# A change to a kernel

A Trainium2 kernel in Tile. Each change is traced through the code before it is run; then its result is given, and at the end why.

## The inputs

From the reference program:

~~~python
D_MODEL = 1024
BATCH = 1
SEQ = 2048
DEPTH = 1
HEAD_DIM = 64
A_HEADS = 4
A_VDIM = 2 * HEAD_DIM
B_HEADS = 8
B_KV_HEADS = 2
B_GROUP = B_HEADS // B_KV_HEADS
IDX_HEADS = 8
IDX_DIM = 64
TOPK_MAX = 256
N_BUCKETS = 32
MAX_DISTANCE = 128
D_FF = 2816
CONV_W = 3
Q_BLOCK = 128
EPS = 1e-6
MIX_WIDTH = A_HEADS * A_VDIM + B_HEADS * HEAD_DIM
IN_SIZES = (A_HEADS * 2 * HEAD_DIM, A_HEADS * 2 * HEAD_DIM, A_HEADS * A_VDIM,
            B_HEADS * HEAD_DIM, B_KV_HEADS * HEAD_DIM, B_KV_HEADS * HEAD_DIM,
            IDX_HEADS * IDX_DIM, IDX_DIM, IDX_HEADS)
IN_COLS = sum(IN_SIZES)
kernel_name = 'hybrid_diffattn_dsa_convffn_block'
_drawn_inputs = setup_inputs
def setup_inputs(seed: int = 0) -> dict:
    key = jax.random.key(seed)
    ks = jax.random.split(key, 24)
    f32 = jnp.float32
    def nrm(k, shape, s):
        return jax.random.normal(k, shape, f32) * s
    L = DEPTH
    return {
        'x': nrm(ks[0], (BATCH, SEQ, D_MODEL), 1.0),
        'c': nrm(ks[1], (BATCH, D_MODEL), 1.0),
        'w_ada': nrm(ks[2], (L, D_MODEL, 6 * D_MODEL), 0.5 * D_MODEL ** -0.5),
        'b_ada': nrm(ks[3], (L, 6 * D_MODEL), 0.01),
        'g_attn': 1.0 + nrm(ks[4], (L, D_MODEL), 0.01),
        'w_in': nrm(ks[5], (L, D_MODEL, IN_COLS), D_MODEL ** -0.5),
        'q_norm_a': 1.0 + nrm(ks[6], (L, HEAD_DIM), 0.01),
        'k_norm_a': 1.0 + nrm(ks[7], (L, HEAD_DIM), 0.01),
        'q_norm_b': 1.0 + nrm(ks[8], (L, HEAD_DIM), 0.01),
        'k_norm_b': 1.0 + nrm(ks[9], (L, HEAD_DIM), 0.01),
        'lam_vecs': nrm(ks[10], (L, 4, HEAD_DIM), 0.1),
        'subln_a': 1.0 + nrm(ks[11], (L, A_VDIM), 0.01),
        'w_out': nrm(ks[12], (L, MIX_WIDTH, D_MODEL), MIX_WIDTH ** -0.5),
        'g_ffn': 1.0 + nrm(ks[13], (L, D_MODEL), 0.01),
        'w_up': nrm(ks[14], (L, D_MODEL, 2 * D_FF), D_MODEL ** -0.5),
        'conv_w': nrm(ks[15], (L, CONV_W, 2 * D_FF), CONV_W ** -0.5),
        'conv_b': nrm(ks[16], (L, 2 * D_FF), 0.01),
        'w_down': nrm(ks[17], (L, D_FF, D_MODEL), D_FF ** -0.5),
        'rel_bias': nrm(ks[18], (N_BUCKETS, A_HEADS + B_HEADS), 0.5),
    }
def setup_inputs(seed=0):
    import zlib
    import numpy as np
    out = dict(_drawn_inputs(seed))
    spreads = {}
    factors = {'b_ada': 4.817,
     'g_attn': 8.0,
     'q_norm_a': 8.0,
     'k_norm_a': 8.0,
     'q_norm_b': 8.0,
     'k_norm_b': 8.0,
     'lam_vecs': 6.337,
     'subln_a': 8.0,
     'g_ffn': 8.0,
     'conv_b': 8.0,
     'rel_bias': 3.213}
    for name, (base, spread) in spreads.items():
        noise = np.random.default_rng([zlib.crc32(name.encode()), seed]).standard_normal(out[name].shape)
        drawn = base * np.exp(spread * noise) if base else spread * noise
        out[name] = __import__('jax').numpy.asarray(drawn.astype(out[name].dtype))
    for name, factor in factors.items():
        out[name] = (out[name] * factor).astype(out[name].dtype)
    return out
~~~

## The kernel

This version passes the check below. Parts that the changes do not touch are left out, as marked.

~~~python
import itertools
import math
from contextlib import ExitStack
import numpy as np
import concourse.bass as bass
import concourse.tile as tile
from concourse import mybir
from concourse._compat import with_exitstack
from concourse.masks import make_identity
F32 = mybir.dt.float32
F16 = mybir.dt.float16
BF16 = mybir.dt.bfloat16
I32 = mybir.dt.int32
AF = mybir.ActivationFunctionType
ALU = mybir.AluOpType
AX = mybir.AxisListType
PSUM = bass.MemoryType.PSUM
DRAM = bass.MemoryType.DRAM
P = 128
T = 2048
D = 1024
KD = D // P
TT = 512
NT = T // TT
NB = T // P
FF = 2816
NFC = FF // P
IN_COLS = 2888
TOPK = 256
EPS = 1e-6
NEG = -1e30
NEGS = -1e38
BIG = 2.0 ** 100
LAM0 = 0.8 - 0.6 * math.exp(-0.3 * 0)
EXPM = 0x7F800000
GROUPS = [
# ... lines 37 to 39 left out
    ("bm", [(2048, 256), (2816, 72)]),
    ("av", [(1024, 512)]),
    ("iq", [(2304, 512)]),
]
FK = [1, 1, 1, 1.2, 1, 1]
OA, OB = .5, 1
E0 = [0, .1, .1, 1, 0, .5, 0, .4, .7, .7, 1]
PRI0, PRA0, PRB0 = 0, 0, 0
PRI, PRA, PRB = 0, 0, 0
EV = 0
RESTN = 4 + 13 * 9 + 37 + 11 * 5
SMALL = 6
SHORT = 8
ORDER = [4, 5, 3, 0, 1, 2]
NE = 4
BUFS = dict(r2k=7, sq=2, wst=4, k4=4, big=4, ring=10, nb=5, q=4, qi=2, ki=2, hl=3, pT=4, f2k=8, g=12, wu=3, mask=2)
ATT0 = dict(big=6, ring=4, nb=5, q=4, ki=1, hl=3, pT=3)
N0 = 100
R_REST = 0.75
R_FIRST = 0.2
RUNS = [(0, 2), (2, 2), (4, 4), (8, 4), (12, 2), (14, 2)]
IW = [(0, .5), (0, .5), (.5, 1.8), (2, 2.8), (3, 3.8), (4, 4.8)]
def bucket_starts():
    n = np.arange(1, 512, dtype=np.float32)
    large = 16 + (np.log(n / np.float32(16)) / np.float32(math.log(8.0)) * np.float32(16)).astype(np.int32)
    large = np.minimum(large, 31)
    return [int(n[np.argmax((large >= b) & (n >= 16))]) for b in range(17, 32)]
@with_exitstack
def block_kernel(ctx: ExitStack, tc, x, c, w_ada, b_ada, g_attn, w_in, q_norm_a, k_norm_a, q_norm_b, k_norm_b,
                 lam_vecs, subln_a, w_out, g_ffn, w_up, conv_w, conv_b, w_down, rel_bias, out, dbg=None, stop=None):
    nc = tc.nc
    dbg = dbg or {}
    x2, out2 = x[0], out[0]
    V, S, G, PE = nc.vector, nc.scalar, nc.gpsimd, nc.tensor
    GE = G
    consts = ctx.enter_context(tc.tile_pool(name="consts", bufs=1))
    small = ctx.enter_context(tc.tile_pool(name="small", bufs=SMALL))
    dram = ctx.enter_context(tc.tile_pool(name="dram", bufs=1, space=DRAM))
    def mm_ps(name="mm", w=512):
        return psum.tile([P, 512], F32, name=name, tag="mm", bufs=PSB["mm"])[:, :w]
    def tp_ps(name="tp"):
        tag = "tp" if "tp" in PSB else "mm"
        return psum.tile([P, 512], F32, name=name, tag=tag, bufs=PSB[tag])
    idf = consts.tile([P, P], F32, name="idf")
    make_identity(nc, idf)
    ones_b = consts.tile([P, P], BF16, name="ones_b")
    V.memset(ones_b, 1.0)
    mhalf = consts.tile([P, 8], F32, name="mhalf")
    V.memset(mhalf, -0.5)
    def column(name, n=1):
        return consts.tile([P, n], F32, name=name)
    def stiny(name, n=1, dt=F32):
        return small.tile([P, n], dt, name=name)
    def pow2_floor(out_, in_):
        V.tensor_scalar(out_.bitcast(I32), in_.bitcast(I32), EXPM, None, op0=ALU.bitwise_and)
    def pow2_inv(out_, in_, e):
        V.tensor_scalar(out_.bitcast(I32), in_.bitcast(I32), -1.0, float((254 + e) << 23), op0=ALU.mult, op1=ALU.add)
    def all_max(pool, out_, in_):
        m = pool.tile([P, P], F32, name="am_b", bufs=2)
        V.tensor_copy(m, in_.to_broadcast([P, P]))
        pm = tp_ps("am")
        PE.transpose(pm[:, :P], m, idf)
        V.tensor_reduce(out_, pm[:, :P], op=ALU.max, axis=AX.X, apply_absolute_value=True)
    def woven(*gens):
        live = [[g_, 0.0, float(w_)] for g_, w_ in gens]
        while live:
            e = min(live, key=lambda a: a[1] / a[2])
            try:
                y_ = next(e[0])
                e[1] += y_
                yield y_
            except StopIteration:
                live.remove(e)
    def until_none(g_):
        for y_ in g_:
            if y_ is None:
                return
            yield y_
    def sooner(n_, g_):
        while True:
            with tc.high_priority(n_):
                y_ = next(g_, False)
            if y_ is False:
                return
            yield y_
    def weave(*gens):
        for _ in woven(*gens):
            pass
    def pipeline(units):
# ... lines 129 to 131 left out
        while True:
            if not done:
                u = next(it, None)
                done = u is None
                if not done:
                    hist.insert(0, list(u))
            if done:
                hist.insert(0, [])
            hist = hist[:4]
            live = [u_[i] for i, u_ in enumerate(hist) if i < len(u_)][::-1]
            if not live:
                return
            while live:
# ... lines 145 to 149 left out
    convT = consts.tile([P, 4, 44], F32, name="convT")
    gvec = consts.tile([P, 64], F32, name="gvec")
    gaT, gfT, baT = gvec[:, 0:8], gvec[:, 8:16], gvec[:, 16:64]
    sc = column("sc", 8)
    ones = consts.tile([P, P], F32, name="ones")
    V.memset(ones, 1.0)
    def vec_setup(pool):
        rows = pool.tile([88, P], F32, name="rows", tag="rows", bufs=1)[0:72]
# ... lines 158 to 164 left out
        cT = pool.tile([P, 8], F32, name="cT")
        V.tensor_copy(cT, pt[:, 0:8])
        th = pool.tile([P, 8], F32, name="sc_th")
# ... lines 168 to 170 left out
    def conv_setup(pool):
        for half in range(2):
            crow = pool.tile([88, P], F32, name="crow", tag="rows", bufs=1)
            for jj in range(2):
                j = 2 * half + jj
                src = conv_w[0, j] if j < 3 else conv_b[0]
                keep(nc.sync.dma_start(crow[44 * jj:44 * jj + 44], src.rearrange("(n p) -> n p", p=P)))
            pt = tp_ps()
            PE.transpose(pt[:, :88], crow, idf[:88, :88])
            V.tensor_copy(convT[:, 2 * half:2 * half + 2, :].rearrange("p a b -> p (a b)"), pt[:, :88])
            yield 0.5
    modT = consts.tile([P, 48], F32, name="modT")
    rows_of = {}
    keep = tc.keep_in_program_order
    anchor = {}
    def set_anchor(bi):
        anchor[bi.ins.engine] = bi.ins
    def hold(bi):
        tc.add_manual_dep(bi.ins, anchor0[bi.ins.engine].name,
                          mybir.DependencyInfo(mybir.DependencyClass.NoSync, mybir.DependencyReason.DATA), reason="order")
    pacing = False
    def pace(bi):
        if pacing and bi.ins.engine in anchor:
            tc.add_manual_dep(bi.ins, anchor[bi.ins.engine].name,
                              mybir.DependencyInfo(mybir.DependencyClass.NoSync, mybir.DependencyReason.DATA), reason="order")
    def ada_load(pool, g, kk):
        if g < 2 and kk == 0:
            wt = pool.tile([P, 2, D], F32, name="wst", tag="wp", bufs=2)
        else:
            wt = pool.tile([P, 2, D], F32, name="wst", bufs=BUFS["wst"])
        nc.sync.dma_start(wt, w_ada[0, kk * P:(kk + 2) * P, g * D:(g + 1) * D].rearrange("(k p) n -> p k n", p=P))
        return wt
    def ada_column(g, pm):
        V.tensor_tensor(modT[:, g * 8:(g + 1) * 8], pm[:, :8], baT[:, g * 8:(g + 1) * 8], op=ALU.add)
    def ada(pool, g):
        acc = pool.tile([P, D], F32, name="ada_acc", tag={1: "wp", 2: "row", 5: "row"}.get(g, "acc"), bufs=2 if g == 1 else 1)
        row = g in (2, 5)
        if row:
            V.memset(acc, 0.0)
            nc.sync.dma_start(acc[0:1], b_ada[0:1, g * D:(g + 1) * D])
        for kk in range(0, 8, 2):
            wt = ada_load(pool, g, kk)
            for k in range(2):
                s = sc[:, kk + k:kk + k + 1]
                if kk + k == 0 and not row:
                    V.tensor_scalar(acc, wt[:, k], s, None, op0=ALU.mult)
                else:
                    V.scalar_tensor_tensor(acc, wt[:, k], s, acc, op0=ALU.mult, op1=ALU.add)
            yield 1
        for _ in range(8 if g > 2 else 0):
            yield 1
        if row:
            for h in range(2):
                hs = slice(h * 512, (h + 1) * 512)
                pm = mm_ps()
                PE.matmul(pm, ones, acc[:, hs], start=True, stop=True)
                V.tensor_copy(acc[:, hs], pm)
            rows_of[g] = acc
            return
        pm = tp_ps()
        for j in range(8):
            PE.matmul(pm[:, j:j + 1], acc[:, j * P:(j + 1) * P], ones[:, 0:1], start=True, stop=True)
        ada_column(g, pm)
    def h_scale(pool, name, gT, g0):
# ... lines 235 to 251 left out
    def w_load(pool, src):
        nk = src.shape[0] // P // 2
        tiles = []
        for i in range(2):
            tiles.append(pool.tile([P, nk, src.shape[1]], F32, name="wst", bufs=BUFS["wst"]))
            nc.sync.dma_start(tiles[i], src[i * nk * P:(i + 1) * nk * P].rearrange("(k p) n -> p k n", p=P))
        return tiles
    def scale_of(mx, s, inv):
        V.tensor_scalar(mx, mx, 1e-30, None, op0=ALU.max)
        e = stiny("prep_e", 1, I32)
        V.tensor_scalar(e, mx.bitcast(I32), 23, None, op0=ALU.logical_shift_right)
        V.tensor_scalar(e, e, -1.0, 409.0, op0=ALU.mult, op1=ALU.add)
        V.tensor_scalar(s.bitcast(I32), e, 1, 23, op0=ALU.logical_shift_right, op1=ALU.logical_shift_left)
        pow2_inv(inv, s, 0)
    def prep(pool, tiles, dst, w, inv, s_out=None, n2_out=None, done=None, held=False, gain=None):
        nk = tiles[0].shape[1]
        step = max(1, 1024 // w)
        pn = psum.tile([P, 512], F32, name="pn", tag="pn", bufs=2)
        prev = None
        pieces = [(i, k0, min(nk, k0 + step)) for i in range(len(tiles)) for k0 in range(0, nk, step)]
        ss = None if n2_out is not None else stiny("prep_ss", 8)
        def sums():
            sq, i, k0, k1 = prev
            for k in range(k0, k1):
                PE.matmul(pn[:, :w], ones_b, sq[:, k - k0], start=(i + k == 0), stop=(i == 1 and k == nk - 1))
        for n_, (i, k0, k1) in enumerate(pieces):
            src = tiles[i][:, k0:k1, :w]
            if gain is not None:
                for k in range(k1 - k0):
                    pace(GE.tensor_tensor(src[:, k], src[:, k], gain, op=ALU.mult))
            sq = pool.tile([P, step, w], BF16, name="prep_sq", tag="sq", bufs=BUFS["sq"])
            q_ = S.activation(sq[:, :k1 - k0], src, AF.Square, accum_out=None if ss is None else ss[:, n_:n_ + 1])
            if held:
                hold(q_)
                held = False
            else:
                pace(q_)
            if ss is None:
                if prev:
                    sums()
                prev = (sq, i, k0, k1)
            yield 1
        yield 1
        mx = n2_out if n2_out is not None else stiny("prep_mx")
        if ss is None:
            sums()
            V.tensor_reduce(mx, pn[:, :w], op=ALU.max, axis=AX.X)
        else:
            PE.matmul(pn[:, :len(pieces)], ones, ss[:, :len(pieces)], start=True, stop=True)
            V.tensor_reduce(mx, pn[:, :len(pieces)], op=ALU.add, axis=AX.X)
        s = s_out if s_out is not None else stiny("prep_s")
        scale_of(mx, s, inv)
        for i, k0, k1 in pieces:
            hi, lo = dst(i)(0), dst(i)(1)
            if len(hi.shape) == 4:
                for c_ in range(k0, k1):
                    src = tiles[i][:, :, c_ * P:(c_ + 1) * P]
                    pace(S.activation(hi[:, :, c_], src, AF.Copy, scale=s))
                    pace(V.scalar_tensor_tensor(lo[:, :, c_], src, s, hi[:, :, c_], op0=ALU.mult, op1=ALU.subtract))
            else:
                src = tiles[i][:, k0:k1, :w]
                pace(S.activation(hi[:, k0:k1], src, AF.Copy, scale=s))
                pace(V.scalar_tensor_tensor(lo[:, k0:k1], src, s, hi[:, k0:k1], op0=ALU.mult, op1=ALU.subtract))
            if done and k1 == nk:
                done(i)
            yield 1
    def rms_rows(xt, n, xn, junk):
        ss = stiny("h_ss", 8)
        for b in range(n):
            S.activation(junk, xt[b], AF.Square, accum_out=ss[:, b:b + 1])
        V.tensor_scalar(ss[:, 0:n], ss[:, 0:n], 1.0 / D, EPS, op0=ALU.mult, op1=ALU.add)
        G.tensor_tensor(ss[:, 4:4 + n], ss[:, 0:n], mhalf[:, 0:n], op=ALU.pow)
        for b in range(n):
            V.tensor_scalar(xn[b], xt[b], ss[:, 4 + b:5 + b], None, op0=ALU.mult)
    def h_chunk(pool, xn, k, gp, sp, hT, c0, tag, bufs):
        pt = tp_ps()
        n = len(xn) * P
        for b, x_ in enumerate(xn):
            PE.transpose(pt[:, b * P:(b + 1) * P], x_[:, k * P:(k + 1) * P], idf)
        hf = pool.tile([P, TT], F32, name="h_f", tag=tag, bufs=bufs)
        a = S.activation(hf[:, :n], pt[:, :n], AF.Identity, scale=gp[:, k:k + 1], bias=sp[:, k:k + 1])
        V.tensor_copy(hT[:, 0, k, c0:c0 + n], hf[:, :n])
        b = V.tensor_tensor(hT[:, 1, k, c0:c0 + n], hf[:, :n], hT[:, 0, k, c0:c0 + n], op=ALU.subtract)
        return a, b
    def acc3(ps, a, b, nk, k0=0, first=True, last=True):
        for k in range(k0, k0 + nk):
            PE.matmul(ps, a(0, k), b(0, k), start=(first and k == k0), stop=False)
            PE.matmul(ps, a(0, k), b(1, k), start=False, stop=False)
            PE.matmul(ps, a(1, k), b(0, k), start=False, stop=(last and k == k0 + nk - 1))
    def split(hi, lo, src, scale):
        S.activation(hi, src, AF.Copy, scale=scale)
        V.scalar_tensor_tensor(lo, src, scale, hi, op0=ALU.mult, op1=ALU.subtract)
    VS = 2.0 ** -14
    QS = 2.0 ** 12
    PB = 14
    inv_in = column("inv_in", 6)
    eps_in = column("eps_in", 6)
    def gain(pool, name, qg, kg):
        t = pool.tile([P, 2], F32, name=name + "_t")
# ... lines 351 to 365 left out
    ka_s = [dram.tile([P, 4, 4, 256], F16, name=f"ka_s{t}") for t in range(NT)]
    va_s = [dram.tile([P, 4, 4, 256], F16, name=f"va_s{t}") for t in range(NT)]
    kb_s = [dram.tile([P, 2, 4, 256], F16, name=f"kb_s{t}") for t in range(NT)]
    vb_s = [dram.tile([P, 2, 4, 128], F16, name=f"vb_s{t}") for t in range(NT)]
    ki_s = [dram.tile([P, 4, 256], F16, name=f"ki_s{t}") for t in range(NT)]
    qa_s = [dram.tile([P, 2048], F16, name=f"qa_s{b}") for b in range(NB)]
    qb_s = [dram.tile([P, 1024], F16, name=f"qb_s{b}") for b in range(NB)]
    qi_s = [dram.tile([P, 4, 1024], F16, name=f"qi_s{t}") for t in range(NT)]
    ot_s = [dram.tile([P, KD, 4, 2, P], F16, name=f"ot_s{t}") for t in range(NT)]
    iw_all = consts.tile([P, NB, 8], F32, name="iw_all")
    def width(g):
        return sum(n for _, n in GROUPS[g][1])
    def w_in_load(pool, g):
        tiles = [pool.tile([P, 4, 512], F32, name="win", bufs=2) for _ in range(2)]
        for i in range(2):
            o = 0
            for c0, n in GROUPS[g][1]:
                nc.sync.dma_start(tiles[i][:, :, o:o + n],
                                  w_in[0, i * 512:(i + 1) * 512, c0:c0 + n].rearrange("(k p) n -> p k n", p=P))
                o += n
        return tiles
    def w_in_first(pool, g, wg, tiles):
        w = width(g)
        sg = stiny("sg")
        yield from prep(pool, tiles, lambda i: lambda hl: wg[:, hl, 4 * i:4 * i + 4, :w], w, inv_in[:, g:g + 1],
                        s_out=sg, held=(g == ORDER[1]))
        ee = eps_in[:, g:g + 1]
        V.tensor_scalar(ee, sg, sHa, None, op0=ALU.mult)
        V.tensor_tensor(ee, ee, ee, op=ALU.mult)
        V.tensor_scalar(ee, ee, EPS, None, op0=ALU.mult)
    def head_norm(pool, ps, g, nh, out_, rep=1):
        sq = pool.tile([P, 512], F32, name="hn_sq", tag="h_f", bufs=2)
        S.activation(sq[:, :nh * 64], ps[:, :nh * 64], AF.Square)
        t = stiny("hn_t", 8)
        V.tensor_reduce(t[:, :nh], sq[:, :nh * 64].rearrange("p (h d) -> p h d", d=64), op=ALU.add, axis=AX.X)
        V.tensor_scalar(t[:, :nh], t[:, :nh], 1.0 / 64, eps_in[:, g:g + 1], op0=ALU.mult, op1=ALU.add)
        r = stiny("hn_r", 8)
        G.tensor_tensor(r[:, :nh], t[:, :nh], mhalf[:, :nh], op=ALU.pow)
        src = ps[:, :nh * 64].rearrange("p (h d) -> p h d", d=64)
        if rep == 2:
            V.tensor_tensor(out_, src[:, :, None, :].to_broadcast([P, nh, 2, 64]),
                            r[:, :nh, None, None].to_broadcast([P, nh, 2, 64]), op=ALU.mult)
        else:
            V.tensor_tensor(out_, src, r[:, :nh, None].to_broadcast([P, nh, 64]), op=ALU.mult)
    bt = {}
    def proj_unit(pool, t, g, b, wg, hT):
        name, w, blk = GROUPS[g][0], width(g), 4 * t + b
        d = {}
        def mm():
            ps = mm_ps(w=w)
            acc3(ps, lambda hl, k: hT[:, hl, k, b * P:(b + 1) * P], lambda hl, k: w_at(wg, hl, k, slice(0, w)), KD)
            if name == "av":
                va = pool.tile([P, 4, 2, P], F16, name="p_va", tag="r2k", bufs=BUFS["r2k"])
                split(va[:, :, 0, :], va[:, :, 1, :], ps.rearrange("p (h e) -> p h e", h=4), VS)
                nc.sync.dma_start(va_s[t][:, :, b], va.rearrange("p h l e -> p h (l e)"))
            elif name == "aq":
                d["qn"] = pool.tile([P, 8, 2, 64], F32, name="qn", tag="k4", bufs=BUFS["k4"])
                head_norm(pool, ps, g, 8, d["qn"], rep=2)
            elif name in ("ak", "bq"):
                d["qn"] = pool.tile([P, 8, 64], F32, name="kn", tag="kn", bufs=2)
                head_norm(pool, ps, g, 8, d["qn"])
            else:
                qn = d["qn"] = pool.tile([P, 3, 2, 64], F32, name="bn", tag="kn", bufs=2)
                V.tensor_copy(qn[:, 2], ps[:, None, 256:320].to_broadcast([P, 2, 64]))
                V.tensor_copy(iw_all[:, blk], ps[:, 320:328])
                if b == 0:
                    bt["v"] = pool.tile([P, 2, 4, 128], F16, name="p_vb", tag="r2k", bufs=BUFS["r2k"])
                    bt["k"] = pool.tile([P, 2, 4, 256], F16, name="p_kb", tag="k4", bufs=BUFS["k4"])
                    bt["i"] = pool.tile([P, 4, 256], F16, name="p_ki", tag="r2k", bufs=BUFS["r2k"])
# ... lines 435 to 441 left out
        def post():
            qn = d.get("qn")
            if name == "aq":
                for half in range(2):
                    qa = pool.tile([P, 4, 2, P], F16, name="p_qa", tag="r2k", bufs=BUFS["r2k"])
# ... lines 447 to 451 left out
            elif name in ("ak", "bq"):
# ... lines 453 to 455 left out
                kt = pool.tile([P, 4, 2, P], F16, name="p_kt", tag="r2k", bufs=BUFS["r2k"])
# ... lines 457 to 464 left out
            elif name == "bm":
                pt = tp_ps()
                for j in range(3):
                    PE.transpose(pt[:, j * P:(j + 1) * P], qn[:, j].rearrange("p r d -> p (r d)"), idf)
                kb, ki = d["k"][:, :, b], d["i"][:, b]
                split(kb[:, :, 0:P], kb[:, :, P:2 * P], pt[:, 0:256].rearrange("p (g q) -> p g q", g=2), gb_c)
                split(ki[:, 0:128], ki[:, 128:256], pt[:, 256:384], VS)
                if b == 3:
                    nc.sync.dma_start(kb_s[t], d["k"])
# ... lines 474 to 476 left out
    def iq_unit(pool, t, pr, wg, hT):
        def mm():
            ps = mm_ps()
            acc3(ps, lambda hl, k: w_at(wg, hl, k, slice(pr * P, (pr + 1) * P)), lambda hl, k: hT[:, hl, k, :], KD)
            qi = pool.tile([P, 4, 2, P], F16, name="p_qi", tag="r2k", bufs=BUFS["r2k"])
            for r in range(2):
                rs = slice(r * 64, r * 64 + 64)
                split(qi[rs, :, r, :], qi[64 - r * 64:128 - r * 64, :, r, :],
                      ps[rs].rearrange("p (b q) -> p b q", b=4), VS)
            nc.sync.dma_start(qi_s[t][:, :, 2 * pr * P:2 * pr * P + 2 * P], qi.rearrange("p b h q -> p b (h q)"))
            yield 5
        return [mm()]
    hTs = {}
    hT_s = {t: dram.tile([P, 2, KD, TT], F16, name=f"hT_s{t}") for t in (0, NT - 1)}
    def h_tile(pool, t, old=None):
        hTs.pop(old, None)
        hTs[t] = pool.tile([P, 2, KD, TT], F16, name="hT", bufs=3)
        if old is not None:
            nc.sync.dma_start(hTs[t], hT_s[t])
    def h_units(pool, t):
        h_tile(pool, t)
        for b0 in (0, 2):
            xt = []
            for b in range(4 * t + b0, 4 * t + b0 + 2):
                xt.append(pool.tile([P, D], F32, name="xt", tag="k4", bufs=BUFS["k4"]))
                nc.sync.dma_start(xt[-1], x2[b * P:(b + 1) * P])
            yield xt
            def one(k):
                if k == 0:
                    junk = pool.tile([P, D], BF16, name="junk", tag="kn", bufs=2)
                    rms_rows(xt, 2, xt, junk)
                    yield 0.5
                for bi in h_chunk(pool, xt, k, gpa, spa, hTs[t], b0 * P, "h_f", 2):
                    set_anchor(bi)
                yield 0.3
            for k in range(KD):
                yield [one(k)]
    def w_at(wg, hl, k, cols):
        return wg[k // 4][:, hl, k % 4, cols] if isinstance(wg, list) else wg[:, hl, k, cols]
    def proj_unit_of(pool, t, g, b, wg):
        return iq_unit(pool, t, b, wg, hTs[t]) if g == 5 else proj_unit(pool, t, g, b, wg, hTs[t])
    def wg_tile(pool):
        return pool.tile([P, 2, KD, 512], F16, name="wg", bufs=2)
    def first_units(pool, pool2, wg):
        def unit(n_, t, b):
            return proj_unit_of(pool, t, ORDER[n_], b, wgs[n_])
        def tile_(n_, t):
            for b in range(4):
                yield unit(n_, t, b)
        def prepare(n_):
            wgs[n_] = wg_tile(pool)
            yield [w_in_first(pool2, ORDER[n_], wgs[n_], tiles.pop(n_))]
            if n_ + 1 < 6:
                tiles[n_ + 1] = w_in_load(pool2, ORDER[n_ + 1])
        wgs = {0: wg}
        tiles = {1: w_in_load(pool2, ORDER[1])}
        for t in range(NT):
            hu = h_units(pool, t + 1) if t + 1 < NT else None
            for b in range(4):
                if hu and b in (0, 2):
                    next(hu)
                yield unit(0, t, b)
                if (t, b) == (0, 3):
                    nc.sync.dma_start(hT_s[0], hTs[0])
                    yield from prepare(1)
                if hu and b in (1, 3):
                    for _ in range(KD):
                        yield next(hu)
            if t == NT - 2:
                yield None
        hTs.pop(0)
        nc.sync.dma_start(hT_s[NT - 1], hTs[NT - 1])
        order = list(range(NT))
        for n_ in range(1, 4):
            order.reverse()
            for t in order:
                yield from tile_(n_, t)
                if t == order[0]:
                    yield from prepare(n_ + 1)
                    h_tile(pool, order[-1], t)
        yield from tile_(4, 0)
        yield from tile_(4, 1)
        yield from prepare(5)
        if EV == 1:
            yield from tile_(4, 2)
        if EV == 2:
            yield from tile_(4, 2)
            yield from tile_(5, 0)
            h_tile(pool, NT - 1, 0)
            yield None
        yield None
        if EV < 2:
            yield from tile_(5, 0)
            h_tile(pool, NT - 1, 0)
            yield None
        for n_, t in (((5, 1), (4, 2), (5, 2), (4, 3), (5, 3)) if not EV else ((5, 1), (5, 2), (4, 3), (5, 3))):
            yield from tile_(n_, t)
    wo_s = dram.tile([P, 2, KD, 2, 512], F16, name="wo_s")
    wu_s = [dram.tile([P, 4, 2, KD, P], F16, name=f"wu_s{g}") for g in range(11)]
    wd_s = [dram.tile([P, NFC, 2, 512], F16, name=f"wd_s{h}") for h in range(2)]
    inv_wo, inv_wu, inv_wd = column("inv_wo", 2), column("inv_wu", 11), column("inv_wd", 11)
    n2_wu = column("n2_wu", 11)
    def prep_rest(pool, todo):
        def to_dram(tiles, shape, view, dram_of, w, **kw):
            out_ = {}
            def dst(i):
                if i not in out_:
                    out_[i] = pool.tile(shape, F16, name="wp", bufs=2)
                return lambda hl: view(out_[i], hl)
            return prep(pool, tiles, dst, w, done=lambda i: dram_of(i, out_[i]), **kw)
        def wo_load(g):
            return w_load(pool, w_out[0, :, g * 512:(g + 1) * 512])
        def wo_(g, tiles):
            return to_dram(tiles, [P, 4, 2, 512], lambda o, hl: o[:, :, hl],
                           lambda i, o: nc.sync.dma_start(wo_s[:, g, 4 * i:4 * i + 4], o), 512,
                           inv=inv_wo[:, g:g + 1], held=(g == 0), gain=rows_of[2][:, g * 512:(g + 1) * 512])
        def wu_load(g):
            return w_load(pool, w_up[0, :, g * 512:(g + 1) * 512])
        def wu_(g, tiles):
            return to_dram(tiles, [P, 4, 2, 4, P], lambda o, hl: o[:, :, hl].rearrange("p c k n -> p k c n"),
                           lambda i, o: nc.sync.dma_start(wu_s[g][:, :, :, 4 * i:4 * i + 4], o), 512,
                           inv=inv_wu[:, g:g + 1], n2_out=n2_wu[:, g:g + 1])
        def wd_load(g):
            t = pool.tile([P, 2, D], F32, name="wst", bufs=BUFS["wst"])
            nc.sync.dma_start(t, w_down[0, 2 * g * P:2 * (g + 1) * P].rearrange("(k p) n -> p k n", p=P))
            return [t]
        def wd_(g, tiles):
            def out_(i, o):
                for h in range(2):
                    nc.sync.dma_start(wd_s[h][:, 2 * g:2 * g + 2], o[:, :, :, h * 512:(h + 1) * 512])
            return to_dram(tiles, [P, 2, 2, D], lambda o, hl: o[:, :, hl], out_, D, inv=inv_wd[:, g:g + 1],
                           gain=rows_of[5])
        ahead = None
        for f, g in todo + [(None, 0)]:
            load, work_ = dict(wo=(wo_load, wo_), wu=(wu_load, wu_), wd=(wd_load, wd_)).get(f, (None, None))
            tiles = load(g) if f else None
            if ahead:
                yield from ahead[0](*ahead[1:])
            ahead = (work_, g, tiles)
    nbt_s = dram.tile([12, P, 2 * P], F32, name="nbt_s")
    nlam, gam, eps_o = column("nlam"), column("gam"), column("eps_o")
    sub_c, ob_c, o_inv = column("sub_c"), column("ob_c"), column("o_inv")
    cmask = consts.tile([P, P], F32, name="cmask")
    cws = consts.tile([P, 3, 44], F32, name="cws")
    sgh, isH = column("sgh"), column("isH")
    sgk, inv_y = column("sgk", 11), column("inv_y")
    halo = consts.tile([P, 44, 2], F32, name="halo")
    def attn_biases(pool):
        V.memset(cmask, 0.0)
        G.affine_select(cmask, cmask, pattern=[[-1, P]], compare_op=ALU.is_ge, fill=NEGS, base=0, channel_multiplier=1)
        W = 384
        tmp = pool.tile([32, 3, W], F32, name="b_tmp", tag="wst", bufs=BUFS["wst"])
        rel, bk, rv = tmp[:, 0], tmp[:, 1], tmp[:12, 2]
        G.iota(rel, pattern=[[-1, W]], base=255, channel_multiplier=0, allow_small_or_imprecise_dtypes=True)
        pidx = pool.tile([32, 1], F32, name="b_pidx")
# ... lines 632 to 636 left out
        rb = pool.tile([32, 12], F32, name="b_rb")
        r31 = pool.tile([32, 12], F32, name="b_r31")
# ... lines 639 to 641 left out
        skew = dram.tile([12, P, W], F32, name="skew")
        pm = tp_ps("pb")[:12, :W]
        PE.matmul(pm, rb, bk, start=True, stop=True)
        up = pool.tile([12, 3], F32, name="b_up")
# ... lines 646 to 656 left out
    def attn_scales(pool, scratch):
# ... lines 658 to 681 left out
        sl = pool.tile([P, 1], F32, name="subl")
# ... lines 683 to 728 left out
    def chunks(n):
        out_, c0 = [], 0
        while c0 < n:
            out_.append((c0, min(n, c0 + 512)))
            c0 += 512
        return out_
    def s_ps(w, tag="s"):
        return psum.tile([P, 512], F32, name=tag, tag=tag, bufs=PSB[tag])[:, :w]
    part = {}
    def big(n):
        w = 512 if n <= 512 else 1024 if n <= 1024 else T
        at = part["at"] if part.get("w") == w else XW
        if at == XW:
            part.update(w=w, at=0, tile=X.tile([P, XW], F32, name="big", tag="big", bufs=BUFS["big"]))
            at = 0
        part["at"] = at + w
        return part["tile"][:, at:at + w]
    def ring(name, src, w=256):
        r = X.tile([P, 4, 256], F16, name=name, tag="ring", bufs=BUFS["ring"])
        nc.sync.dma_start(r[:, :, :w], src)
        return r
    def nb_tile(name="nb"):
        return X.tile([P, 2 * P], F32, name=name, tag="nb", bufs=BUFS["nb"])
    def q_tile(name, src, tag="q"):
        q = X.tile([P, 8 if tag == "qi" else 4, P], F16, name=name, tag=tag, bufs=BUFS[tag])
        n = src.shape[1] // P
        nc.sync.dma_start(q[:, 0:n].rearrange("p h q -> p (h q)"), src)
        return q
    def logits(ps, l, c0, c1, n, near, far, mx, nm):
        f = min(c1, max(c0, n - 256))
        for a0, a1 in ((c0, f), (f, c1)):
            if a1 <= a0:
                continue
            src, acc = ps[:, a0 - c0:a1 - c0], mx[:, nm:nm + 1]
            if a0 >= n - 256:
                V.tensor_tensor_reduce(l[:, a0:a1], src, near[:, 256 - (n - a0):256 - (n - a1)], 1.0, -3e38,
                                       op0=ALU.add, op1=ALU.max, accum_out=acc)
            elif far is None:
                V.tensor_scalar(l[:, a0:a1], src, 1.0, None, op0=ALU.mult, op1=ALU.max, accum_out=acc)
            else:
                V.tensor_tensor_reduce(l[:, a0:a1], src, far[:, a0:a1], 1.0, -3e38, op0=ALU.add, op1=ALU.max,
                                       accum_out=acc)
            nm += 1
        return nm
    def weights_v(d, i, src, scale, pv):
        queue = []
        for b0 in range(0, i + 1, 4):
            b1 = min(b0 + 4, i + 1)
            w = (b1 - b0) * P
            hl = X.tile([P, 1024], F16, name="hl", bufs=BUFS["hl"])
            split(hl[:, :w], hl[:, w:2 * w], src[:, b0 * P:b1 * P], scale)
            pp = X.tile([P, 8, P], F16, name="pT", bufs=BUFS["pT"])
            nc.sync.dma_start(pp[:, :2 * (b1 - b0)], hl[:, :2 * w], transpose=True)
            queue.append((pp, b0, b1))
            if len(queue) > LAG:
                pv(*queue.pop(0))
            yield (b1 - b0) * 0.15
        while queue:
            yield 0.1
            pv(*queue.pop(0))
    def a_units(b0, nb_):
        t = b0 // 4
        for h in range(4):
            ks = [ring("ka", ka_s[tt][:, h]) for tt in range(t + 1)]
            vs = [ring("va", va_s[tt][:, h]) for tt in range(t + 1)]
            nb = nb_tile()
            nc.sync.dma_start(nb, nbt_s[h])
            for i in range(b0, b0 + nb_):
                if i % 2 == 0:
                    os_ = X.tile([P, 2, P], F32, name="oas", bufs=2)
                yield a_unit(t, h, i, i - 1 if i % 2 else None, ks, vs, nb, os_[:, i % 2], os_)
    def a_unit(t, h, i, first, ks, vs, nb, out_, os_):
        n = (i + 1) * P
        d = {}
        def s1():
            qt = q_tile("qa", qa_s[i][:, h * 512:(h + 1) * 512])
            d["L"], d["sum"] = [], stiny("a_sum", 2)
            for cc in range(2):
                l = big(n)
                d["L"].append(l)
                mx = stiny("a_mx", 5)
                nm = 0
                for c0, c1 in chunks(n):
# ... lines 812 to 814 left out
                    PE.matmul(ps, qt[:, 2 * cc + 1], rhs, start=False, stop=True)
                    nm = logits(ps, l, c0, c1, n, nb, None, mx, nm)
                    yield (c1 - c0) / 960 + 0.15
                m = stiny("a_m")
# ... lines 819 to 821 left out
        def s2():
# ... lines 823 to 831 left out
            def pv(pp, b0, b1):
                for j in range(b0, b1):
                    v = vs[j // 4][:, j % 4]
                    hi, lo = pp[:, j - b0], pp[:, b1 - 2 * b0 + j]
                    PE.matmul(po[:, 0:256], hi, v, start=(j == 0), stop=False)
                    PE.matmul(po[:, 0:128], lo, v[:, 0:128], start=False, stop=(j == i))
            yield from weights_v(d, i, L[0], gam, pv)
            o = X.tile([P, 2, P], F32, name="oa", bufs=2)
# ... lines 840 to 845 left out
            G.tensor_tensor(ss[:, 3:4], ss[:, 2:3], mhalf[:, 0:1], op=ALU.pow)
            V.tensor_scalar(out_, o[:, 0], ss[:, 3:4], None, op0=ALU.mult)
        def s3():
            n_ = i - first + 1
            pt = s_ps(n_ * P)
            for j in range(n_):
                PE.transpose(pt[:, j * P:(j + 1) * P], os_[:, j], idf)
            ot = X.tile([P, 2, 2, P], F16, name="ota", bufs=1)
            pt = pt.rearrange("p (b q) -> p b q", q=P)
            split(ot[:, :, 0], ot[:, :, 1], pt, sub_c)
            nc.sync.dma_start(ot_s[t][:, h, first % 4:first % 4 + n_], ot)
            yield 0.5
        return [s1(), s2()] if first is None else [s1(), s2(), s3()]
    mask_s = {i: dram.tile([P, (i + 1) * P], BF16, name=f"mask_s{i}") for i in range(2, NB)}
    def att_i(b0, nb_):
        t = b0 // 4
        for b1 in range(max(b0, 2), b0 + nb_, 2):
            blks = [b1, b1 + 1]
            scs, mks, qis = [], [], []
            for i in blks:
                scs.append(X.tile([P, XW], F32, name="sc", bufs=2))
                mks.append(X.tile([P, XW], BF16, name="mask", bufs=2))
                qis.append(q_tile("qi", qi_s[i // 4][:, i % 4], "qi"))
            rl = X.tile([P, 2, 512], F32, name="relu", tag="junk", bufs=1)
            nr = 0
            for c in range(t + 1):
                ki = X.tile([P, 4, 256], F16, name="ki", bufs=BUFS["ki"])
                nc.sync.dma_start(ki, ki_s[c])
                for j, i in enumerate(blks):
                    n = (i + 1) * P
                    sc_, qi = scs[j], qis[j]
                    c0, c1 = c * 512, min(c * 512 + 512, n)
                    if c1 <= c0:
                        continue
                    kk = ki[:, 0:(c1 - c0) // P]
                    for h in range(8):
                        ps = s_ps(c1 - c0, "si")
                        PE.matmul(ps, qi[:, h], kk[:, :, 0:P], start=True, stop=False)
                        PE.matmul(ps, qi[:, h], kk[:, :, P:2 * P], start=False, stop=True)
                        w = iw_all[:, i, h:h + 1]
                        if h == 0:
# ... lines 887 to 897 left out
            st = X.tile([P, 4, 2], I32, name="sel", bufs=2)
            K, M, C, FL = st[:, 0], st[:, 1], st[:, 2], st[:, 3]
            cf = X.tile([P, 4, 2], F32, name="self", bufs=2)
            cnt, thr, tf, fl = cf[:, 0], cf[:, 1], cf[:, 2], cf[:, 3]
            ns = [(i + 1) * P for i in blks]
            junk = X.tile([P, XW], BF16, name="cjunk", tag="junk", bufs=1)
# ... lines 904 to 907 left out
            def count(j, op, src):
                V.tensor_scalar(junk[:, :ns[j]], src[j][:, :ns[j]], C[:, j:j + 1].bitcast(F32), None, op0=op,
                                op1=ALU.add, accum_out=cnt[:, j:j + 1])
            def flip(j=0, j1=2):
                V.tensor_scalar(M[:, j:j1], M[:, j:j1], -2 ** 31, None, op0=ALU.bitwise_xor)
# ... lines 913 to 917 left out
            for bit in range(30, -1, -1):
                for j in range(2):
                    if j == 0 and (bit > 15 or b0 < SHORT):
                        count(j, ALU.is_ge, mks if bit > 15 else scs)
                    else:
# ... lines 923 to 925 left out
                V.scalar_tensor_tensor(K, FL, bit, K, op0=ALU.logical_shift_left, op1=ALU.bitwise_or)
                if bit == 16 and b0 >= SHORT:
                    flip(0, 1)
                    V.memset(thr[:, 0:1], 2.0 * TOPK - 0.5 - ns[0])
# ... lines 930 to 946 left out
            for j, i in enumerate(blks):
                n = ns[j]
                th_, mk = Cf[:, j:j + 1], mks[j]
                cs = X.tile([P, XW], F16, name="cs", tag="junk", bufs=1)
# ... lines 951 to 957 left out
    def b_units(b0, nb_):
        t = b0 // 4
        for g in range(2):
            ks = [ring("kb", kb_s[tt][:, g]) for tt in range(t + 1)]
            vs = [ring("vb", vb_s[tt][:, g], 128) for tt in range(t + 1)]
            nbs = []
            for r in range(4):
# ... lines 965 to 970 left out
    def b_pairs(b0, nb_):
        for p0 in range(b0, b0 + nb_, 2):
            yield from pipeline(b_units(p0, 2))
            yield None
    def b_unit(t, g, b, r, ks, vs, nb, st):
# ... lines 976 to 978 left out
        def s1():
            if r == 0:
                st["q"] = q_tile("qb", qb_s[i][:, g * 512:(g + 1) * 512])
                st["o"] = X.tile([P, 4, 64], F32, name="ob", bufs=2)
                if i >= 2:
                    st["m"] = X.tile([P, XW], BF16, name="mask_in", bufs=BUFS["mask"])
                    nc.sync.dma_start(st["m"][:, :n], mask_s[i])
            near = nb
            if i >= 2:
                near = nb_tile("nbm")
                G.tensor_tensor(near, nb, st["m"][:, n - 256:n], op=ALU.add)
            l = d["l"] = big(n)
            mx = stiny("b_mx", 5)
            nm = 0
            for c0, c1 in chunks(n):
                ps = s_ps(c1 - c0)
                kk = ks[c0 // 512][:, 0:(c1 - c0) // P]
                PE.matmul(ps, st["q"][:, r], kk[:, :, 0:P], start=True, stop=False)
                PE.matmul(ps, st["q"][:, r], kk[:, :, P:2 * P], start=False, stop=True)
                nm = logits(ps, l, c0, c1, n, near, st.get("m"), mx, nm)
                yield (c1 - c0) / 960 + 0.15
            m = d["m"] = stiny("b_m", 3)
# ... lines 1001 to 1003 left out
        def s2():
# ... lines 1005 to 1007 left out
            def pv(pp, b0, b1):
                for j in range(b0, b1):
                    v = vs[j // 4][:, j % 4]
                    hi, lo = pp[:, j - b0], pp[:, b1 - 2 * b0 + j]
                    PE.matmul(po[:, 0:128], hi, v[:, 0:128], start=(j == 0), stop=False)
                    PE.matmul(po[:, 0:64], lo, v[:, 0:64], start=False, stop=(j == i))
            yield from weights_v(d, i, d["l"], 2.0 ** PB, pv)
            tmp = X.tile([P, 64], F32, name="obt", bufs=2)
            S.activation(tmp, po[:, 64:128], AF.Copy, scale=m[:, 2:3])
            V.scalar_tensor_tensor(st["o"][:, r], po[:, 0:64], m[:, 2:3], tmp, op0=ALU.mult, op1=ALU.add)
        def s3():
            pt = s_ps(512)
            for j in range(2):
                PE.transpose(pt[:, j * P:(j + 1) * P], st["o"][:, 2 * j:2 * j + 2].rearrange("p r e -> p (r e)"), idf)
            ot = X.tile([P, 2, 2, P], F16, name="otb", bufs=2)
            split(ot[:, :, 0], ot[:, :, 1], pt[:, 0:256].rearrange("p (k q) -> p k q", k=2), ob_c)
            nc.sync.dma_start(ot_s[t][:, 4 + 2 * g:6 + 2 * g, b].rearrange("p k l q -> p k (l q)"),
                              ot.rearrange("p k l q -> p k (l q)"))
            yield 0.5
        return [s1(), s2(), s3()] if r == 3 else [s1(), s2()]
    x1_s = [[dram.tile([TT, D], F32, name=f"x1_s{t}_{v}") for v in range(2)] for t in range(NT)]
    def f2k(name, w=TT):
        return Z.tile([P, TT + 2], F32, name=name, tag="f2k", bufs=BUFS["f2k"])[:, :w]
    def g_tile(name, shape, dt=F16):
        return Z.tile(shape, dt, name=name, tag="g", bufs=BUFS["g"])
    def out_proj(bs, nb_, hT):
        ots = []
        t = bs // 4
        for k in range(KD):
            o = g_tile("ot", [P, 4, 2, P])
            ots.append(o)
        for b0 in range(0, nb_, 2):
            if b0:
                yield None
            for k in range(KD):
                nc.sync.dma_start(ots[k][:, b0:b0 + 2], ot_s[t][:, k, bs % 4 + b0:bs % 4 + b0 + 2])
            x1, xn = {}, []
            for half in range(2):
                hs = slice(half * 512, half * 512 + 512)
                ps = [mm_ps(), mm_ps()]
                for k0 in range(0, KD, 2):
                    wo = Z.tile([P, 2, 2, 512], F16, name="wo", tag="wu", bufs=BUFS["wu"])
                    nc.sync.dma_start(wo, wo_s[:, half, k0:k0 + 2])
                    for j in range(2):
                        acc3(ps[j], lambda hl, k: ots[k][:, b0 + j, hl], lambda hl, k: wo[:, k - k0, hl], 2, k0,
                             first=(k0 == 0), last=(k0 == KD - 2))
                    yield 2.6
                for j in range(2):
                    rows = slice((bs % 4 + b0 + j) * P, (bs % 4 + b0 + j + 1) * P)
                    xt = f2k("xt3")
                    nc.sync.dma_start(xt, x2[(bs + b0 + j) * P:(bs + b0 + j + 1) * P, hs])
                    x_ = x1[j, half] = f2k("x1")
                    V.scalar_tensor_tensor(x_, ps[j], inv_wo[:, half:half + 1], xt, op0=ALU.mult, op1=ALU.add)
                    nc.sync.dma_start(x1_s[t][0][rows, hs], x_)
            ss = stiny("h2_ss", 8)
            junk = f2k("junk2").bitcast(BF16)[:, 0:512]
            for j in range(2):
                for half in range(2):
# ... lines 1066 to 1072 left out
            yield 3
            for k in range(KD):
                pt = tp_ps()
                for j in range(2):
                    PE.transpose(pt[:, j * P:(j + 1) * P], x1[j, k // 4][:, (k % 4) * P:(k % 4 + 1) * P], idf)
                hf = f2k("hf3", 256)
                S.activation(hf, pt[:, :256], AF.Identity, scale=gpf[:, k:k + 1], bias=spf[:, k:k + 1])
                cs = slice(b0 * P, b0 * P + 256)
                V.tensor_copy(hT[:, 0, k, cs], hf)
                V.tensor_tensor(hT[:, 1, k, cs], hf, hT[:, 0, k, cs], op=ALU.subtract)
                yield 0.3
    def ffn(b0, nb_):
        t, n = b0 // 4, nb_ * P
        rows = slice(b0 % 4 * P, b0 % 4 * P + n)
        hT = Z.tile([P, 2, KD, TT], F16, name="h2T", bufs=1)
        yield from out_proj(b0, nb_, hT)
        for hf_ in range(2):
            g = []
            for c_ in range(11 * hf_, 11 * hf_ + 11):
                ab = []
                for q in range(2):
                    cc = c_ + 22 * q
                    wu = Z.tile([P, 2, KD, P], F16, name="wu", tag="wu", bufs=BUFS["wu"])
                    nc.sync.dma_start(wu, wu_s[cc // 4][:, cc % 4])
                    ps = mm_ps(w=n)
                    acc3(ps, lambda hl, k: wu[:, hl, k], lambda hl, k: hT[:, hl, k, :n], KD)
                    ut = f2k("ut", n + 2)
                    G.tensor_copy(ut[:, 0:2], halo[:, cc])
                    S.activation(ut[:, 2:], ps, AF.Copy)
                    a = f2k("ua", n)
                    S.activation(a, ps, AF.Identity, scale=cws[:, 2, cc:cc + 1], bias=convT[:, 3, cc:cc + 1])
                    V.scalar_tensor_tensor(a, ut[:, 1:n + 1], cws[:, 1, cc:cc + 1], a, op0=ALU.mult, op1=ALU.add)
# ... lines 1105 to 1115 left out
            for j0 in range(0, nb_, 2):
                for half in range(2):
# ... lines 1118 to 1123 left out
                    for k0 in range(0, 11, 2):
                        k1 = min(11, k0 + 2)
                        wd = Z.tile([P, 2, 2, 512], F16, name="wd", tag="wu", bufs=BUFS["wu"])
# ... lines 1127 to 1138 left out
        live = {n_: [g_, float(w_), 0.0, t0, t1, after] for n_, (g_, w_, t0, t1, after) in parts.items()}
        def due(n_):
            p_ = live[n_]
            return p_[3] + (p_[4] - p_[3]) * min(1.0, p_[2] / max(1, p_[1]))
# ... lines 1143 to 1153 left out
    def fill():
        nonlocal Z
        with tc.tile_pool(name="ffn", bufs=1) as Z:
            for run in RUNS:
                yield from ffn(*run)
                yield None
# ... lines 1160 to 1168 left out
    Z = None
    LAG = 2
    PSB = dict(mm=3, tp=3, pn=2)
    with tc.tile_pool(name="early", bufs=1) as pool:
        with tc.tile_pool(name="psum1", bufs=1, space=PSUM) as psum, tc.tile_pool(name="early2", bufs=1) as pool2:
# ... lines 1174 to 1188 left out
            def rest():
                attn_biases(pool2)
                yield from ada(pool2, 2)
                yield from prep_rest(pool2, [("wo", 0), ("wo", 1)])
                yield from woven((prep_rest(pool2, [("wu", g) for g in range(11)]), 11 * 9),
                                 (itertools.chain(ada(pool2, 5), conv_setup(pool2)), 13))
                yield from woven((prep_rest(pool2, [("wd", g) for g in range(11)]), 11 * 5),
                                 (itertools.chain(ada(pool2, 3), ada(pool2, 4)), 24))
# ... lines 1197 to 1209 left out
            scratch = pool2.tile([P, D], F32, name="scratch", tag="acc", bufs=1)
            attn_scales(pool2, scratch)
            ffn_setup(pool2, scratch)
        PSB = dict(mm=2, tp=1, s=2, si=2, o=1)
        bufs = dict(BUFS)
        BUFS.update(ATT0)
        XW = 512
        with tc.tile_pool(name="psum1b", bufs=1, space=PSUM) as psum, tc.tile_pool(name="att0", bufs=1) as X:
            ci, ca, cb = work[0]
            bg = sooner(PRB0, b_pairs(*RUNS[0]))
            timeline(dict(M=(pipeline(until_none(fu)), 20, E0[0] * N0, E0[1] * N0, ()),
                          N=(pipeline(fu), 132, E0[2] * N0, E0[3] * N0, ("M",)),
# ... lines 1222 to 1228 left out
    PSB = dict(mm=2, s=3, si=2, o=1)
    XW = T
    part.clear()
    with tc.tile_pool(name="psum2", bufs=1, space=PSUM) as psum, tc.tile_pool(name="att", bufs=1) as X:
        fl = fill()
        parts = {}
        def pos(u):
            u = min(max(u, 0), len(RUNS) - .001)
            return ats[int(u)] + (u - int(u)) * (ats[int(u) + 1] - ats[int(u)])
        def fpos(r):
            a = ats[r + 1]
            b = ats[r + 2] if r + 2 < len(ats) else a + 200
            return a, a + FK[r] * (b - a)
# ... lines 1242 to 1262 left out
_INS = ['x', 'c', 'w_ada', 'b_ada', 'g_attn', 'w_in', 'q_norm_a', 'k_norm_a', 'q_norm_b', 'k_norm_b', 'lam_vecs',
        'subln_a', 'w_out', 'g_ffn', 'w_up', 'conv_w', 'conv_b', 'w_down', 'rel_bias']
def kernel(**inputs):
# ... lines 1266 to 1270 left out
    for name in _INS:
        a = np.ascontiguousarray(inputs[name])
        arrays[f"in_{name}_dram"] = a
        args.append(nc.dram_tensor(f"in_{name}_dram", a.shape, mybir.dt.from_np(a.dtype), kind="ExternalInput").ap())
    args.append(nc.dram_tensor("out_0_dram", (1, T, D), F32, kind="ExternalOutput").ap())
# ... lines 1276 to 1280 left out
~~~

## The check

Each version is built for the chip and then run in the instruction-level simulator with its race detector on. The run must end, and the outputs must be finite and agree with the reference within bounds. A version can fail by a data race, a semaphore race, a deadlock, NaN or inf, wrong values, a read of memory that it has not written, or a refusal by the build. The simulator fills memory that was never written with NaN and refuses most reads of bytes that still belong to an earlier tile. Tile gives a tile its slot at its first write; tiles of one tag take their slots in the order in which the code first writes them, while other ready work may be reordered; a deadlock over slots is found when the kernel is built.

## Change 1, to the kernel above

~~~diff
--- before.py
+++ after.py
@@ -52,7 +52,8 @@
 SHORT = 8
 ORDER = [4, 5, 3, 0, 1, 2]
 NE = 4
-BUFS = dict(r2k=7, sq=2, wst=4, k4=4, big=4, ring=10, nb=5, q=4, qi=2, ki=2, hl=3, pT=4, f2k=8, g=12, wu=3, mask=2)
+NHT = 4
+BUFS = dict(wp=1, r2k=5, sq=2, wst=4, k4=3, big=4, ring=10, nb=5, q=4, qi=2, ki=2, hl=3, pT=4, f2k=8, g=12, wu=3, mask=2)
 ATT0 = dict(big=6, ring=4, nb=5, q=4, ki=1, hl=3, pT=3)
 N0 = 100
 R_REST = 0.75
@@ -195,7 +196,7 @@
                               mybir.DependencyInfo(mybir.DependencyClass.NoSync, mybir.DependencyReason.DATA), reason="order")
     def ada_load(pool, g, kk):
         if g < 2 and kk == 0:
-            wt = pool.tile([P, 2, D], F32, name="wst", tag="wp", bufs=2)
+            wt = pool.tile([P, 2, D], F32, name="wst", tag="wp", bufs=BUFS["wp"])
         else:
             wt = pool.tile([P, 2, D], F32, name="wst", bufs=BUFS["wst"])
         nc.sync.dma_start(wt, w_ada[0, kk * P:(kk + 2) * P, g * D:(g + 1) * D].rearrange("(k p) n -> p k n", p=P))
@@ -203,7 +204,7 @@
     def ada_column(g, pm):
         V.tensor_tensor(modT[:, g * 8:(g + 1) * 8], pm[:, :8], baT[:, g * 8:(g + 1) * 8], op=ALU.add)
     def ada(pool, g):
-        acc = pool.tile([P, D], F32, name="ada_acc", tag={1: "wp", 2: "row", 5: "row"}.get(g, "acc"), bufs=2 if g == 1 else 1)
+        acc = pool.tile([P, D], F32, name="ada_acc", tag={1: "wp", 2: "row", 5: "row"}.get(g, "acc"), bufs=BUFS["wp"] if g == 1 else 1)
         row = g in (2, 5)
         if row:
             V.memset(acc, 0.0)
@@ -489,8 +490,10 @@
     hTs = {}
     hT_s = {t: dram.tile([P, 2, KD, TT], F16, name=f"hT_s{t}") for t in (0, NT - 1)}
     def h_tile(pool, t, old=None):
+        if NHT == 4 and old is not None:
+            return
         hTs.pop(old, None)
-        hTs[t] = pool.tile([P, 2, KD, TT], F16, name="hT", bufs=3)
+        hTs[t] = pool.tile([P, 2, KD, TT], F16, name="hT", bufs=NHT)
         if old is not None:
             nc.sync.dma_start(hTs[t], hT_s[t])
     def h_units(pool, t):
@@ -537,15 +540,17 @@
                     next(hu)
                 yield unit(0, t, b)
                 if (t, b) == (0, 3):
-                    nc.sync.dma_start(hT_s[0], hTs[0])
+                    if NHT < 4:
+                        nc.sync.dma_start(hT_s[0], hTs[0])
                     yield from prepare(1)
                 if hu and b in (1, 3):
                     for _ in range(KD):
                         yield next(hu)
             if t == NT - 2:
                 yield None
-        hTs.pop(0)
-        nc.sync.dma_start(hT_s[NT - 1], hTs[NT - 1])
+        if NHT < 4:
+            hTs.pop(0)
+            nc.sync.dma_start(hT_s[NT - 1], hTs[NT - 1])
         order = list(range(NT))
         for n_ in range(1, 4):
             order.reverse()
@@ -581,7 +586,7 @@
             out_ = {}
             def dst(i):
                 if i not in out_:
-                    out_[i] = pool.tile(shape, F16, name="wp", bufs=2)
+                    out_[i] = pool.tile(shape, F16, name="wp", bufs=BUFS["wp"])
                 return lambda hl: view(out_[i], hl)
             return prep(pool, tiles, dst, w, done=lambda i: dram_of(i, out_[i]), **kw)
         def wo_load(g):
~~~

### Trace

1. The diff, in order.
 - `BUFS`: new `wp=1`, `r2k` 7 to 5, `k4` 4 to 3; new constant `NHT = 4`.
 - `ada_load`: the `g < 2 and kk == 0` tile, tag "wp", goes from 2 slots to `BUFS["wp"]`.
 - `ada`: for g == 1 the accumulator, also tag "wp", goes from 2 slots to `BUFS["wp"]`.
 - `h_tile`: returns at once when `old` is given; tag "hT" has 4 slots instead of 3.
 - `first_units`: both stores to `hT_s` and the `hTs.pop(0)` are skipped.
 - `to_dram`: the staged F16 "wp" tile has one slot.

2. hT with four slots. `h_units(pool, t)` calls `h_tile(pool, t)` with `old=None`, so each token chunk's entry is written by `h_chunk`. Chunks 1, 2 and 3 are produced inside the t loop of `first_units`, at t = 0, 1, 2; chunk 0 must be produced in lines left out, since `unit(0, 0, 0)` already reads `hTs[0]`. Four tiles meet four slots, and none needs an earlier one's release.

3. Does any later read find a missing or stale `hTs` entry? In the reversing loop, n_ = 1 walks 3,2,1,0 and then calls `h_tile(pool, 0, 3)`; the order at the call is [3,2,1,0], so order[-1] = 0 and t = 3. It returns before `hTs.pop(old, None)`, so 0 and 3 both stay. n_ = 2 walks 0,1,2,3 and n_ = 3 walks 3,2,1,0 over entries that are all present. The final units (5,1), (5,2), (5,3) and `tile_(5, 0)` read the same dictionary. Closed by `if NHT == 4 and old is not None: return`.

4. The dropped DRAM traffic. The only printed reader of `hT_s` is `nc.sync.dma_start(hTs[t], hT_s[t])` under `if old is not None`, which is never reached. No reader of unwritten DRAM remains. The waits on those DMAs are Tile's and go with them.

5. Tag k4 with three slots. `h_units` takes two `xt` per half-chunk: the first pair fills two slots, the next pair's first tile takes the third, and its second waits for the transposes of the first pair. Those transposes need only `hf` and PSUM. The "bm" group holds one `p_kb` over four blocks, and "aq" holds a `qn` per unit, without both in one unit. No cycle appears in the printed lines; post's rest is partly left out.

6. Tag r2k with five slots. "bm" holds `p_vb` and `p_ki` over b = 0..3, two slots; the other printed users (`p_va`, `p_qa`, `p_kt`, `p_qi`) are written by a split and then stored by DMA. With a neighbouring group's units in flight three slots remain, and each drains by its own store. No printed tile waits on a later one.

7. Staged "wp" with one slot. For w_up, w = 512, nk = 4 and step = 2, so the pieces are (0,0,2), (0,2,4), (1,0,2), (1,2,4). `dst(0)` makes the tile, pieces 0 and 1 write hi and lo, and at k1 == nk `done(0)` issues the store. Only then does `dst(1)` make the second tile, which waits for that store. The store waits on nothing of tile 1. For w_down there is one tile per call. This serialises but does not cycle.

8. Space. Per partition, hT adds 2*8*512*2 = 16384 bytes. "wp" drops 8192 (2*1024*4), r2k drops 2*2048 = 4096, k4 drops 4096. While both early pools are open the change is zero. After `early2` closes, the "early" pool alone is 8192 bytes larger next to "att0". Early: hT 65536, wg 32768, k4 12288, r2k 10240, kn 4096, h_f 4096, in all 129024. The att0 tiles visible come to roughly 70272, for 199296 of about 208 KiB. About 13.7 KB is left for consts, small and unprinted tiles; the printed consts and small tiles are around 9 to 10 KB. The total cannot be fully formed because tiles are left out; it does not show a refusal.

9. ada for g = 1 with one "wp" slot. In `ada(pool, 1)`, `acc` has tag "wp" by `{1: "wp", ...}`, from `pool`. `ada_load(pool, 1, 0)` also allocates tag "wp" from that same `pool`. The `tile()` call for `acc` comes first, but a slot is given at first write. The first write in code order is `nc.sync.dma_start(wt, w_ada[0, 0:256, 1024:2048]...)`: wt takes the only slot.

10. What writes `acc` first? `row` is false for g = 1, so there is no memset. At kk = 0, k = 0 the branch runs `V.tensor_scalar(acc, wt[:, k], s, None, op0=ALU.mult)`. This needs a slot for `acc` while it reads `wt`. The slot frees only once all accesses to `wt` are done, and these are this very instruction and the k = 1 `scalar_tensor_tensor(acc, wt[:, k], s, acc, ...)`. So the release of `wt` waits for an instruction that waits for the release of `wt`. With two slots, `wt` and `acc` sat side by side; the old `bufs=2` fed exactly that.

11. Could something break the cycle? Other kk values (2, 4, 6) use tag "wst", hence do not help. g = 0 has `acc` in tag "acc", so only its `wt` uses "wp", and that closes: the slot frees after its two vector reads. Can g = 1 go uncalled? `rest()` calls 2, 5, 3 and 4; the calls for 0 and 1 would be in lines left out. But `modT[:, 8:16]` is written only through `ada_column(1, pm)`, the tag table has an explicit key 1, and modT holds 48 columns for six groups. Whichever pool is passed, both tiles come from it.

12. Could the scheduler write `acc` before the DMA into `wt`? The first write of `acc` reads `wt`, so a true data dependency forbids it, on every schedule.

13. Forecast. The hT residency, dropped spills and one-slot staging close in steps 2 to 7, and the space sum shows no overflow. The g = 1 accumulator and its first weight tile share one slot while one instruction needs both; that is certain on any order once `ada(pool, 1)` is traced, and a slot deadlock is found at build. The remaining doubt is the unseen call and the unfinished space sum.

Verdict before the run: it deadlocks (chance of passing: 4 in 100).

### Result

The version deadlocked.

~~~text
DeadlockException: Deadlock detected!
Tile ada_acc_1546 (needed by I-1547, InstMemset from kernel.py::210) is waiting for a slot of tag 'row' of pool 'early2' (bufs=1); all of that tag's slots are held by ada_acc_601.
Tile xt_454 (needed by I-455, InstDMACopy from kernel.py::505) is waiting for a slot of tag 'k4' of pool 'early' (bufs=3); all of that tag's slots are held by xt_222, xt_224, xt_452.
Tile ada_acc_279 (needed by I-282, InstTensorScalarPtr from kernel.py::217) is waiting for a slot of tag 'wp' of pool 'early2' (bufs=1); all of that tag's slots are held by wst_280.
Tile wst_604 (needed by I-605, InstDMACopy from kernel.py::202) is waiting for a slot of tag 'wst' (without tag= or offset=, a tile's tag is its name) of pool 'early2' (bufs=4); all of that tag's slots are held by b_tmp_562, wst_288, wst_296, wst_304.
Tile win_835 (needed by I-837, InstDMACopy from kernel.py::384) is waiting for a slot of tag 'win' (without tag= or offset=, a tile's tag is its name) of pool 'early2' (bufs=2); all of that tag's slots are held by win_520, win_521.
If the tiles on a line above must be live at the same time, raise bufs= for their tag or give some of them another tag.
  line 1281, in kernel: with _tile.TileContext(nc, schedule_with_timeline_sim=True) as tc:
~~~

## Trying a fix

Steps 9, 10 and 12 found it: the third line has ada_acc_279, needed by I-282 at line 217, waiting for the one slot of 'wp' held by wst_280. A repair must part them; moving the weight tile to 'wst', like its three successors, keeps `wp=1`.

~~~diff
--- before.py
+++ after.py
@@ -196,5 +196,5 @@
                               mybir.DependencyInfo(mybir.DependencyClass.NoSync, mybir.DependencyReason.DATA), reason="order")
     def ada_load(pool, g, kk):
-        if g < 2 and kk == 0:
+        if g == 0 and kk == 0:
             wt = pool.tile([P, 2, D], F32, name="wst", tag="wp", bufs=BUFS["wp"])
         else:
~~~

For g = 1 only `acc` uses "wp", and its four weight tiles fit the four "wst" slots, each freed by its two vector reads. g = 0 keeps its first tile in "wp" without an accumulator there. The other message lines are likely consequences through modT. The patch adds no bytes. The remaining risks are the larger "early" pool beside "att0", with about 13.7 KB for unprinted tiles, and left-out users of "k4" and "r2k". Chance of passing: 84 in 100.

The patched version passed the check.

The run confirms that freeing the one "wp" slot of g = 1's weight tile ends the deadlock, and that the version fits and gives right values; the patched version was not run on a chip. Two sentences of the try need correcting. The first and fourth lines of the message do not come through modT alone: three of the four "wst" slots are held by g = 1's later weight tiles, whose readers wait for the same accumulator, and the fourth by b_tmp_562. wst_604, g = 2's first weight tile, waits for a slot of that tag, and so ada_acc_601, g = 2's accumulator, keeps the "row" slot that g = 5's needs. The about 13.7 KB also has to hold the printed consts and small tiles, so only about 6 KB of it was left for unprinted tiles. The patch cures the fault for the check. It keeps `wp=1` and gives up some load-ahead: g = 0's three and g = 1's four weight tiles now share four "wst" slots. Restoring two "wp" slots would cost 8192 bytes per partition.

## Why change 1 failed

The rule is that two tiles of one tag that a single instruction touches need two slots, where one is first written by that instruction and the other is read by it. It follows from the code and is borne out by the message and the run. Before the change `bufs=2` on tag "wp" gave the accumulator and the weight tile that it reads a slot each.

On a chip. The build stops while the instructions are being ordered, so no program exists and nothing reaches a chip.

The trace in hindsight. Steps 9, 10 and 12 decided it.

Step 3 is false: "n_ = 1 walks 3,2,1,0 and then calls". The test `if t == order[0]` fires after the first tile, t = 3, before 2, 1 and 0. The arguments 0 and 3 and the early return stand.

Step 5 is false: "Those transposes need only `hf` and PSUM". They read `x_` and `idf` and write `pt`; `hf` is made afterwards, by an activation that also reads `gp` and `sp`.

Step 11's unseen call for g = 1 is settled by the message: the tiles exist, in pool 'early2'. Step 8's unfinished sum is settled by the pass: the patched version fits. Its "around 9 to 10 KB" is too high: the printed consts and small tiles come to under 8 KB per partition, even with each tile rounded up to 32 bytes. Steps 2, 5 and 6 partly rested on left-out lines; the patched version keeps four "hT", three "k4" and five "r2k" slots, and its pass shows no cycle there.

To carry over. When a change lowers a tag's `bufs`, list every pair of tiles of that tag that one instruction touches together: an accumulator first written by an instruction that reads a tile of the same tag needs a second slot.
